# A change to a kernel

A Trainium2 kernel in raw Bass. Each change is traced through the code before it is run; then its result is given, and at the end why.

## The inputs

From the reference program:

~~~python
D_MODEL = 1024
BATCH = 1
SEQ = 256
DEPTH = 2
EPS = 1e-6
D_FF = -(-8 * D_MODEL // (3 * 256)) * 256
POOL_WINDOWS = (2, 4, 8, 16)
POOL_WIDTH = D_MODEL // 2
POOL_GROUP = POOL_WIDTH // len(POOL_WINDOWS)
HGRN_HEADS = 4
HGRN_DK = 128
HGRN_DV = (D_MODEL // 2) // HGRN_HEADS
HGRN_CHUNK = 64
HGRN_KW = HGRN_HEADS * HGRN_DK
HGRN_VW = HGRN_HEADS * HGRN_DV
HYB_IN = POOL_WIDTH + 2 * HGRN_KW + 2 * HGRN_VW
HYB_OUT = POOL_WIDTH + HGRN_VW
DIL_GROUPS = ((128, 1), (512, 4), (2048, 16))
ATT_HEADS_PER_GROUP = 8
ATT_HEAD_DIM = 64
ATT_GROUP_WIDTH = ATT_HEADS_PER_GROUP * ATT_HEAD_DIM
N_ATT_HEADS = len(DIL_GROUPS) * ATT_HEADS_PER_GROUP
ATT_QKV = 3 * len(DIL_GROUPS) * ATT_GROUP_WIDTH
ATT_OUT = ATT_GROUP_WIDTH
REL_BUCKETS = 32
REL_MAX_DIST = 2048
N_HYB = (DEPTH + 1) // 2
N_ATT = DEPTH // 2
D_MIX = D_MODEL
FOX_HEADS = 8
FOX_HEAD_DIM = 64
FOX_WIDTH = FOX_HEADS * FOX_HEAD_DIM
Q_BLOCK = 128
S5_WIDTH = D_MIX - FOX_WIDTH
S5_GROUP = 16
S5_STATE = 64
def setup_inputs(seed=0):
    out = dict(first_inputs(seed))
    for name, value in second_inputs(seed + 1).items():
        if name != "x":
            out[name + "_2"] = value
    return out
def setup_inputs(seed=0):
    import zlib
    import numpy as np
    out = dict(_drawn_inputs(seed))
    spreads = {}
    factors = {'s5_a_re_2': 64.0,
     's5_a_im_2': 33.464,
     's5_log_dt_2': 41.136,
     's5_b_re_2': 40.496,
     's5_b_im_2': 38.424,
     's5_c_re_2': 51.176,
     's5_c_im_2': 43.112,
     's5_b_glu_2': 52.529,
     'mlstm_conv_b_2': 27.375,
     'mlstm_i_bias_2': 36.987,
     'moe_b_group_2': 22.079,
     'moe_b_expert_2': 26.955}
    for name, (base, spread) in spreads.items():
        noise = np.random.default_rng([zlib.crc32(name.encode()), seed]).standard_normal(out[name].shape)
        drawn = base * np.exp(spread * noise) if base else spread * noise
        out[name] = jnp.asarray(drawn.astype(out[name].dtype))
    for name, factor in factors.items():
        out[name] = (out[name] * factor).astype(out[name].dtype)
    return out
~~~

## The kernel

This version passes the check below. Parts that the changes do not touch are left out, as marked.

~~~python
import math
from contextlib import ExitStack
import numpy as np
import concourse.bass as bass
from concourse import mybir
ALU = mybir.AluOpType
ACTF = mybir.ActivationFunctionType
F32 = mybir.dt.float32
F32R = mybir.dt.float32r
I32 = mybir.dt.int32
AX = mybir.AxisListType
P = 128
S = 256
# ... lines 14 to 39 left out
    out, at = {}, 0
# ... lines 41 to 46 left out
CO, CN = offsets(CONST_COLS)
AO, AN = offsets(AUX_COLS)
def weight_plan():
    out, first = [], {}
# ... lines 51 to 55 left out
        for at, count in ranges:
# ... lines 57 to 114 left out
PLAN, FIRST = weight_plan()
# ... lines 116 to 134 left out
    at = 1
# ... lines 136 to 151 left out
        at = last + (4 if p < 5 else 5)
    return step, total, end
ADA_STEP, ADA_TOTAL, ADA_END = ada_plan()
# ... lines 155 to 158 left out
def ada_places():
    piece = {x: n for n, xs in ADA_STEP.items() for x in xs}
    piece.update((x, 22) for x in ADA_BEHIND_LEVELS)
    place, count, before, load = [], [], [], {}
    times, last = {}, {}
    for x in range(96):
# ... lines 165 to 180 left out
        if x >= 20:
            early = piece[x] - (9 if 24 <= x < 28 else 3 if 28 <= x < 32 else 8 if 32 <= x < 40 else 6)
            if 22 <= i < 28:
                early = max(early, FIRST["ffn", 0])
# ... lines 185 to 188 left out
def raw_plan():
    place, count, before = [], [], []
    last, times, near, far = {}, {}, 0, 0
    for n, (_, kind, _, _, _) in enumerate(PLAN):
# ... lines 193 to 207 left out
        self.sem, self.n = sem, 0
class Own:
    def __init__(self, e, sig):
        self.e, self.sig, self.last = e, sig, None
    def __call__(self, ins, sig=None):
        sig = sig or self.sig
# ... lines 214 to 218 left out
        sem, n = u.free
# ... lines 220 to 222 left out
    def wait(self, at=None):
        sem, n = at or self.last
        self.e.wait_ge(sem, n)
class Use:
    def __init__(self, b, fill, free, before, piece):
        self.b, self.fill, self.free, self.before, self.piece = b, fill, free, before, piece
class Ring:
    def __init__(self, base, fill, free):
        self.base, self.fill, self.free = base, fill, free
        size = len(fill)
        self.i, self.filled, self.freed, self.prior, self.uses = 0, [0] * size, [0] * size, [None] * size, {}
    def take(self, tag, piece, k=1, fill=None, free=None):
# ... lines 235 to 237 left out
        before = []
# ... lines 239 to 252 left out
        self.uses[tag] = u
        return u
def v3(ap, n):
    return ap.rearrange("p (a b) -> p a b", a=n)
# ... lines 257 to 260 left out
def wide(ap, n):
    return ap.unsqueeze(2).to_broadcast([ap.shape[0], ap.shape[1], n])
class Region:
    def __init__(self, t, at, end):
        self.t, self.at, self.end = t, at, end
    def take(self, n):
        at = self.at
# ... lines 268 to 270 left out
def build(nc, a, out):
    ctx = ExitStack()
    with ctx:
# ... lines 274 to 281 left out
        def sig(name):
            return Sig(ctx.enter_context(nc.semaphore(name)))
        PSA = ctx.enter_context(nc.psum_tensor("PSA", [P, 2048], F32))
        PSB = ctx.enter_context(nc.psum_tensor("PSB", [P, 2048], F32))
        XT = sb("XT", 2048)
        XH = sb("XH", 2048, F32R)
        XL = sb("XL", 2048, F32R)
        GHF = plain("GHF", 2048)
        GH = sb("GH", 2048, F32R)
        GLF = plain("GLF", 2048)
        GL = sb("GL", 2048, F32R)
# ... lines 293 to 295 left out
        T1 = sb("T1", 2048)
        T2R = rounded("T2R", 2048)
        T2 = sb("T2", 2048)
        RS = sb("RS", 1024)
# ... lines 300 to 303 left out
        AR = sb("AR", ARENA)
        MC = sb("MC", 168)
        SM = sb("SM", 800)
        CT = sb("CT", CN)
# ... lines 308 to 315 left out
        s_hi, s_lo, s_used = sig("s_hi_made"), sig("s_lo_made"), sig("s_piece_used")
# ... lines 317 to 319 left out
        s_xn, s_v, s_y, s_upd, s_fin = (sig(f"s_{n}_made") for n in ("xn", "v", "y", "upd", "fin"))
        s_gh, s_gl = sig("s_gh_made"), sig("s_gl_made")
        ring = Ring(0, [sig(f"s_bank{i}_filled").sem for i in range(4)], [sig(f"s_bank{i}_free").sem for i in range(4)])
# ... lines 323 to 334 left out
        ident, onesd = cst("ident"), cst("onesd")
        xh, xl = v3(XH[:, :], 8), v3(XL[:, :], 8)
        gh, gl = v3(GH[:, :], 8), v3(GL[:, :], 8)
        t2 = v3(T2[:, :], 8)
        junk, diag = T2[:, :], v3(T2[:, 1792:2048], 2)
# ... lines 340 to 342 left out
        st_post, st_pre, st_ln = (MC[:, 96 + 24 * i:120 + 24 * i] for i in range(3))
        def bank(b, lo=0, hi=512, p=P, p0=0):
            t = PSA if b < 4 else PSB
            o = (b % 4) * 512
            return t[p0:p0 + p, o + lo:o + hi]
        def quarter(t, b):
            return t[:, 512 * b:512 * b + 512]
# ... lines 350 to 360 left out
        ends = sorted(list(FIRST.values())[1:] + [len(PLAN)])
        def used(n):
            stage = sum(1 for x in ends if x <= n)
            if n + 1 in ends:
                return s_y.sem, 4 * (stage + 1)
            return s_used.sem, n + 1 - stage
        GLB, at = {}, 0
        for name, n in (("hyb", 3), (("ffn", 0), NF), ("att", 2), (("ffn", 1), NF), ("fox", 4), (("moe", 0), NTURN),
                        ("mls", 3), (("moe", 1), NTURN)):
            GLB[name] = at
            at += n
        STAGE = {n: i for i, n in enumerate(FIRST)}
# ... lines 373 to 376 left out
        w2, w4, w8 = (v3(r.take(4 * 272), 4) for _ in range(3))
        dif, YP = v3(r.take(1024), 4), v3(r.take(1024), 4)
        Qh, Kh, Fh, Sg = (r.take(1024) for _ in range(4))
# ... lines 380 to 384 left out
        ada_at += [AR[:, x:x + 1024] for x in range(2048, 15360, 1024)] + [T1[:, 0:1024]]
# ... lines 386 to 393 left out
        r = Region(AR, 0, ARENA)
        btab = r.take(6144)
        aqf, akf = v3(r.take(3072), 12), v3(r.take(3072), 12)
# ... lines 397 to 403 stand in the diff
        fkf, fvt = v3(r.take(1024), 4), v3(r.take(1024), 2)
        fcf, fcw = r.take(256)[0:8, :], r.take(256)[0:8, :]
        fot = AR[:, r.at + 256:r.at + 1280]
        fSb, fpts = [r.take(256) for _ in range(3)], [r.take(256) for _ in range(2)]
        sC, sS = ([v3(r.take(1024), 4) for _ in range(4)] for _ in range(2))
        s5c = [r.take(16) for _ in range(13)]
# ... lines 410 to 414 left out
        Br, Bi, sGr, sGi = (v3(x, 4) for x in (T1[:, 0:1024], T1[:, 1024:2048], T2[:, 0:1024], T2[:, 1024:2048]))
        sHr, Nn = v3(RS[:, :], 4), v3(ACC[:, :], 4)
        fq_at, fk_at = (tuple(v3(x[:, 1024 * y:1024 * y + 1024], 4) for y in range(2)) for x in (GHF, GLF))
        r = Region(AR, 0, ARENA)
        mqk = [v3(r.take(2048), 8) for _ in range(2)]
        mvt, mog = v3(r.take(2048), 2), v3(r.take(2048), 8)
        mpad, macc = [r.take(260) for _ in range(4)], [r.take(256) for _ in range(4)]
        mlf, mg, mmr, mwk = (r.take(256)[0:8, :] for _ in range(4))
        mSb, mDb = [r.take(256) for _ in range(3)], [r.take(256) for _ in range(2)]
        mpts = [r.take(256) for _ in range(2)]
# ... lines 425 to 427 left out
        eouts = [(r.take(1024), r.take(1024)) for _ in range(3)] + [
            (t[:, 0:1024], t[:, 1024:2048]) for t in (T2R,)]
        eperm_at = r.at
        eperm = [r.take(256) for _ in range(NJOB)]
# ... lines 432 to 434 left out
        epick = [r.take(256) for _ in range(2)]
# ... lines 436 to 452 left out
        r_c, r_zero, r_end, r_base, r_le = (small(4) for _ in range(5))
        r_qq, r_q, r_a, r_tf = v3(small(8), 2), small(2), small(1), small(NJOB)
        etab = [small(8) for _ in range(2)]
        eshare_at = sm_at[0]
        eshare = v4(small(32), 2, 4)
        ecount = [eshare[:, 0, 0, :]] + [small(4) for _ in range(NJOB - 2)] + [eshare[:, 1, 3, :]]
        r_tile, r_job = small(NJOB).bitcast(I32), small(NJOB).bitcast(I32)
        assert sm_at[0] <= 448, sm_at
        mx, den, rd = SM[:, 448:464], SM[:, 464:480], SM[:, 480:496]
# ... lines 462 to 466 left out
        s_neg, s_exp, s_val, s_td = (sig(f"s_{n}_made") for n in ("neg", "exp", "val", "td"))
# ... lines 468 to 472 left out
        s_md, s_msb, s_mg, s_mh = (sig(f"s_{n}_made") for n in ("mdec", "msb", "mg", "mh"))
        s_open = sig("s_gates_open")
        s_rd, s_ra = sig("s_route_dve"), sig("s_route_act")
# ... lines 476 to 481 stand in the diff
        s_mix, s_share, s_ecount = (sig(f"s_{n}_made") for n in ("mix", "share", "ecount"))
        def psb_free(stage):
            if stage == 0:
                return []
            return [(s_xn.sem, 4 * stage)] if stage <= 4 else [(s_v.sem, 4 * (stage - 4))]
        block = ctx.enter_context(nc.Block())
        @block.tensor
        def _(e):
            taken = [0]
            def mm(o, l, r, start, stop, skip=False):
                return e.matmul(o, l, r, start=start, stop=stop, skip_group_check=skip)
            def mm3(o, lh, ll, rh, rl, start, stop):
                e.matmul(o, lh, rh, start=start, stop=False, skip_group_check=True)
                e.matmul(o, lh, rl, start=False, stop=False, skip_group_check=True)
                return e.matmul(o, ll, rh, start=False, stop=stop, skip_group_check=True)
            def use(tag, k=1, of=ring, fill=None, free=None):
                u = of.take(tag, taken[0] - 1, k, fill, free)
# ... lines 499 to 510 stand in the diff
                u = use(("ada", p), 2 if part == 2 else 1, of=ada_ring(p))
                e.wait_ge(s_adastep.sem, ada_count(8 * p + 7))
                if part == 2:
# ... lines 514 to 519 left out
            def piece():
                n = taken[0]
                if n in ADA_TOTAL:
                    ada_total(ADA_TOTAL[n])
                taken[0] += 1
                e.wait_ge(s_lo.sem, n + 1)
                return n, hi_slot(n), lo_slot(n)
            def half_of_features(u, half, stage):
                n, h, l = piece()
                h, l = v3(h, 4), v3(l, 4)
                for f in range(2):
                    for k in range(4):
# ... lines 532 to 534 left out
                        t = mm3(bank(u.b, f * 256, f * 256 + 256), h[:, k, f * P:(f + 1) * P],
# ... lines 536 to 538 left out
            def features(tag, stage, free=None):
                u = use(tag, fill=used(taken[0] + 1), free=free)
                u.piece = taken[0] + 1
# ... lines 542 to 568 left out
            def down(i, made, first, last, bank_of=lambda b: 4 + b):
                n, h, l = piece()
                e.wait_ge(s_gl.sem, made)
                for b in range(4):
                    ts, fs = slice(b // 2 * P, b // 2 * P + P), slice(b % 2 * 512, b % 2 * 512 + 512)
                    t = mm3(bank(bank_of(b)), gh[:, i, ts], gl[:, i, ts], h[:, fs], l[:, fs], first, last)
                    if last:
                        t.then_inc(s_y.sem, 1)
                if not last:
                    t.then_inc(s_used.sem, 1)
            def down_by_tiles(rows, made, last, bank_of=lambda b: 4 + b, first=False):
                ps = []
                for m in range(2):
                    ts = slice(m * P, m * P + P)
                    for x, i in enumerate(rows):
                        end = last and x == len(rows) - 1
                        if m == 0:
                            ps.append(piece())
                            e.wait_ge(s_gl.sem, made[x])
                        n, h, l = ps[x]
                        for half in range(2):
                            fs = slice(half * 512, half * 512 + 512)
                            t = mm3(bank(bank_of(2 * m + half)), gh[:, i, ts], gl[:, i, ts], h[:, fs], l[:, fs],
                                    first and x == 0, end)
                            if end:
                                t.then_inc(s_y.sem, 1)
                        if m and not end:
                            t.then_inc(s_used.sem, 1)
            def into_features(stage, src, by, ready, each=1):
                st = STAGE[stage]
                for j in range(8):
                    o = j % each * 256
                    if o == 0:
                        u = use(("tp", st, j), free=(s_t2.sem, 8 * st + j + each))
                    if j % 4 == 0:
                        e.wait_ge(*ready[j // 4])
                    for m in range(2):
                        to, part = bank(u.b, o + m * P, o + m * P + P), src[:, m * 1024 + j * P:m * 1024 + j * P + P]
                        t = e.transpose(to, part, ident) if by is None else mm(to, part, by[m], True, True)
                    if j % each == each - 1:
                        t.then_inc(u.fill[0], 1)
            def into_features_by_tiles(st, by, ready, between):
                us = [use(("tp", st, j), free=(s_t2.sem, 8 * st + j + 2)) for j in range(0, 8, 2)]
                for m in range(2):
                    e.wait_ge(*ready[m])
                    for j in range(8):
                        o, at = j % 2 * 256 + m * P, m * 1024 + j * P
                        to, part = bank(us[j // 2].b, o, o + P), XT[:, at:at + P]
                        t = e.transpose(to, part, ident) if by is None else mm(to, part, by[:, m, :], True, True)
                        if m and j % 2:
                            t.then_inc(us[j // 2].fill[0], 1)
                    if m == 0:
                        for _ in range(between):
                            mm(bank(4, 0, 256), ident, cst("hm", 0, 256), True, True)
            def pre(n):
# ... lines 624 to 630 stand in the diff
                    e.wait_ge(sem, n)
            def layer_norm(k):
                st = STAGE[STAGES[5 + k]]
                for m in range(2):
                    each = 2 if m else 4
                    for j in range(0, 8, each):
                        u = use(("tp", st, m, j),
# ... lines 638 to 640 left out
                        for x in range(each):
                            at = m * 1024 + (j + x) * P
                            t = mm(bank(u.b, x * P, x * P + P), T1[:, at:at + P], ediag[:, m, :], True, True)
                        t.then_inc(u.fill[0], 1)
                    if m == 0:
                        e.wait_ge(s_ta.sem, 8 * k + 4)
                        for _ in range(4):
                            mm(bank(5, 0, 256), ident, cst("hm", 0, 256), True, True)
            def layer_norm_and_logits(k):
                l = k // 2
                st = STAGE["moe", l]
                wr = v3(par("wr", l * 160, 160), 8)
                for m in range(2):
                    each = 4 if k and m == 0 else 2
                    for j in range(0, 8, each):
                        u = use(("tp", st, m, j),
# ... lines 657 to 659 left out
                        for x in range(each):
                            at = m * 1024 + (j + x) * P
                            t = mm(bank(u.b, x * P, x * P + P), T1[:, at:at + P], diag[:, m, :], True, True)
# ... lines 663 to 680 left out
            def turn_out(stage, src, tiles):
                us = [use((stage, "tf", f), free=(s_gl.sem, GLB[stage] + f // 2 + 1)) for f in range(0, 4, 2)]
                for m in range(2):
                    e.wait_ge(s_ot.sem, tiles + m + 1)
                    for f in range(4):
                        u = us[f // 2]
                        t = e.transpose(bank(u.b, f % 2 * 256 + m * P, f % 2 * 256 + m * P + P),
                                        src[:, m * 512 + f * P:m * 512 + (f + 1) * P], ident)
                        if m and f % 2:
                            t.then_inc(u.fill[0], 1)
# ... lines 691 to 773 left out
            u = use("rb", 2, free=(s_yh.sem, 1))
# ... lines 775 to 784 left out
            def gated(stage, n, aside):
                for i in range(n + 1):
# ... lines 787 to 791 left out
                    if i:
                        if i == 1:
                            aside(-1)
                            wait_sums_read(STAGE[stage])
# ... lines 796 to 801 left out
            def bias_rows(at):
                if at == 4:
                    u = use("brow")
# ... lines 805 to 809 left out
            def att_project(kind, x, g):
                if kind == "v":
                    tokens(("v", x, g))
                else:
                    column((kind, x, g), "att")
            def att_scores(i):
# ... lines 816 to 820 left out
                u = use(("as", i), 2)
# ... lines 822 to 827 left out
            def att_value(i):
                h, qt = divmod(i, 2)
                n = 3 * (qt + 1)
                if i % 8 == 0:
                    e.wait_ge(*ring.uses["v", i // 8, 2].free)
                e.wait_ge(*pring.uses["pt", i].free)
# ... lines 834 to 840 stand in the diff
                for g in range(3):
                    att_project(kind, 0, g)
# ... lines 843 to 863 stand in the diff
                                                  (27, lambda r, i: v4(blk, 2, 4)[:, r, i, :]))):
                    if at == where:
                        e.wait_ge(s_s5b.sem, 1 + k)
                        for r in range(2):
                            u = use(("s5t", k, r))
                            for i in range(4):
                                t = e.transpose(bank(u.b, i * P, i * P + P), src(r, i), ident)
                            t.then_inc(u.fill[0], 1)
            gated(("ffn", 1), NF, s5_blocks)
            into_features_by_tiles(STAGE["fox"], None, [(s_xn.sem, 14), (s_xn.sem, 16)], 9)
            u = use("fgate")
            e.wait_ge(s_foxg.sem, 16)
            for k in range(8):
                e.wait_ge(s_t2.sem, 8 * STAGE["fox"] + k + 1)
                t = mm(bank(u.b, 0, 256, p=8), foxg[:, k, :], t2[:, k, :], k == 0, k == 7)
            t.then_inc(u.fill[0], 1)
            def s5_in(i):
                for pair in range(2):
                    us = [use(("s5b", i, 2 * pair + x)) for x in range(2)]
                    for r in range(2):
                        for x, u in enumerate(us):
                            rows = slice(64 * pair + 32 * x, 64 * pair + 32 * x + 32)
# ... lines 886 to 888 left out
            def s5_out(i):
                u = use(("s5y", i))
# ... lines 891 to 896 left out
            def fox_value(i):
# ... lines 898 to 902 left out
                t.then_inc(s_val.sem, 1)
# ... lines 904 to 914 left out
            wait_sums_read(STAGE["fox"])
            e.wait_ge(s_rows.sem, 4)
            def fox_scores(i):
# ... lines 918 to 921 left out
                u = use(("fs", i), free=(s_exp.sem, 16 + i + 1))
                mm(bank(u.b, n - P, n), ident, cst("causal"), True, False, skip=True)
# ... lines 924 to 927 left out
            for i in range(18):
# ... lines 929 to 936 left out
                if 1 <= i <= 16:
                    turn(16 + i - 1, fSb[(i - 1) % 3], (i - 1) % 2 + 1, (s_exp.sem, 16 + i))
                if i == 0:
                    features(("fq", 1), "fox")
                if i == 2:
                    features(("fk", 1), "fox")
                if i == 5:
                    tokens(("fv", 1))
# ... lines 945 to 951 stand in the diff
                    for f in range(2):
                        for k in ks:
                            ff = 2 * s + f
# ... lines 955 to 958 left out
            for s in range(2):
                down(s, GLB["fox"] + 1, s == 0, False)
            us = [use(("glu", s)) for s in range(2)]
# ... lines 962 to 964 left out
            down(2, GLB["fox"] + 2, False, False)
            s5_out(3)
            down(3, GLB["fox"] + 2, False, False)
            e.wait_ge(s_ys.sem, 2)
            gate_units(us, [3])
            down_by_tiles(range(4, 8), [GLB["fox"] + 3 + x // 2 for x in range(4)], True)
            layer_norm_and_logits(0)
            def ranks(l):
                busy(2)
                u = use((("moe", l), "ranks"))
# ... lines 975 to 981 left out
            def gather(l, tile):
                u = use((("moe", l), "in", tile), 2, free=(s_xlj.sem, 4 * l + 2 * tile + 2))
# ... lines 984 to 998 left out
            def moe(l):
# ... lines 1000 to 1017 left out
                def turn_product(i):
                    u = use((stage, "turned", i), free=(s_gl.sem, GLB[stage] + i + 1))
# ... lines 1020 to 1023 left out
                def expert_down(i):
                    j, x = divmod(i, 4)
                    if x == 0:
                        wait_sums_read(STAGE[stage])
                        if j >= 2:
                            e.wait_ge(s_eol.sem, 2 * NJOB * l + 2 * j - 2)
                    for kk in range(2):
                        n, h, lo = piece()
                        e.wait_ge(s_gl.sem, GLB[stage] + i + 1)
                        g = 2 * (i % 2) + kk
                        for half in range(2):
                            fs = slice(512 * half, 512 * half + 512)
# ... lines 1036 to 1041 left out
                def open_back(b):
                    use((stage, "back", b), fill=(s_y.sem, 4 * STAGE[stage] + b + 1),
                        free=(s_v.sem, 4 * (2 * l + 1) + b + 1))
                def put_back(b, jobs):
# ... lines 1046 to 1051 left out
                    if j == NJOB - 1:
                        t.then_inc(s_y.sem, 1)
# ... lines 1054 to 1091 left out
            u = use("mgate", free=(s_mg.sem, 2))
            e.wait_ge(s_mlsg.sem, 64)
            for k in range(8):
                e.wait_ge(s_t2.sem, 8 * STAGE["mls"] + k + 1)
# ... lines 1096 to 1117 left out
            def mls_value(i):
# ... lines 1119 to 1129 left out
                t.then_inc(s_val.sem, 1)
# ... lines 1131 to 1139 left out
            wait_sums_read(STAGE["mls"])
            def mls_sums(b):
                return ring.uses["mdown", b].b
            for i in range(18):
                if i < 16:
                    mls_scores(i)
                if i == 16:
                    for b in range(4):
                        use(("mdown", b), fill=(s_y.sem, 4 * STAGE["mls"] + b + 1), free=(s_v.sem, 8 + b + 1))
# ... lines 1149 to 1163 left out
        def _(e):
            A = Own(e, s_act)
            high, known = [0], [0]
            def act(o, i, f, bias=0.0, scale=1.0, accum=None):
                if accum is None:
                    return e.activation(o, i, f, bias=bias, scale=scale)
                return e.activation(o, i, f, bias=bias, scale=scale, accum_out=accum)
            def hi_to(n):
                while high[0] <= min(n, KNOWN[known[0]]):
                    m = high[0]
                    high[0] += 1
                    e.wait_ge(s_raw[RAW_PLACE[m]].sem, 16 * RAW_COUNT[m])
                    if m >= NSPLIT:
                        sem, k = used(m - NSPLIT)
                        e.wait_ge(sem, k)
                    A(e.copy(hi_slot(m), raw_slot(m)), s_hi)
            def filled(u):
                if u.piece >= 0:
                    hi_to(u.piece + LOOK)
                e.wait_ge(*u.fill)
            def stage_done(stage, j):
                hi_to(ends[STAGE[stage]] - 1 + LOOK)
                e.wait_ge(s_y.sem, 4 * STAGE[stage] + j + 1)
            def square(out, src, sum_, bias=0.0):
                A(act(out, src, ACTF.Square, bias=bias, scale=1.0 / 32.0, accum=sum_), s_sq)
# ... lines 1189 to 1191 left out
                A(act(t2[:, j, :], bank(u.b, j % 2 * 256, j % 2 * 256 + 256), ACTF.Identity, bias=bias, scale=scale),
                  s_t2)
            def pre(n):
                for b in range(4):
                    if n:
                        e.wait_ge(s_xn.sem, 4 * (n - 1) + b + 1)
                    square(bank(4 + b) if n else quarter(junk, b), quarter(XT, b), st_pre[:, b:b + 1])
                shift, sc = MC[:, n * 24:n * 24 + 8], MC[:, n * 24 + 8:n * 24 + 16]
                if n == 0:
                    hi_to(0)
                e.wait_ge(*(ring if n else pring).uses["ada", ADA_PARTS.index((n, 0))].free)
                for j in range(8):
                    if n == 0 and j == 4:
                        hi_to(1)
                    keep_features(n, j, sc[:, j:j + 1], shift[:, j:j + 1])
            def post(n, stage):
                for b in range(4):
# ... lines 1209 to 1215 stand in the diff
                def squares(m):
                    e.wait_ge(s_mu.sem, 2 * k + m + 1)
                    square(PSB[:, m * 1024:m * 1024 + 1024], XT[:, m * 1024:m * 1024 + 1024], st_ln[:, 8 + m:9 + m],
# ... lines 1219 to 1238 left out
            def keep_turned(i, n, dst, val):
                u = pring.uses["pt", i]
                filled(u)
                if i % 16 >= 2:
                    e.wait_ge(s_val.sem, val)
                o = (u.b - 4) * 512
                e.copy(dst[:, 0:n * P], PSB[:, o:o + n * P]).then_inc(u.free[0], 1)
            def high_out(stage):
                for f in range(0, 4, 2):
                    u = ring.uses[stage, "tf", f]
                    filled(u)
                    A(e.copy(gh[:, f:f + 2, :], v3(bank(u.b), 2)), s_gh)
# ... lines 1251 to 1284 left out
            A.frees(e.copy(A2, v3(bank(u.b), 4)), u)
            u = ring.uses["o"]
            filled(u)
            A(act(T1[:, 0:1024], PSA[:, u.b * 512:u.b * 512 + 1024], ACTF.Square), s_sqh)
            hi_to(ring.uses["rb"].piece + LOOK)
            e.wait_ge(s_yh.sem, 1)
            for x in (4, 6):
                A(e.copy(gh[:, x:x + 2, :], v3(YH, 4)[:, x - 4:x - 2, :]), s_gh)
            post(0, "hyb")
            pre(1)
            def gate(stage, i):
                u = ring.uses[stage, "g", i]
                filled(u)
                if i >= 2:
                    e.wait_ge(s_gl.sem, GLB[stage] + i - 1)
                A.frees(act(tmps[STAGE[stage]][i % 2], v3(bank(u.b), 2), ACTF.Silu), u)
            def high_of(stage, i):
                u = ring.uses[stage, "u", i]
                hi_to(u.piece + LOOK)
# ... lines 1304 to 1307 left out
                A(e.copy(gh[:, 2 * (i % 2):2 * (i % 2) + 2, :], tmps[STAGE[stage]][i % 2]), s_gh)
            for i in range(NF):
                gate(("ffn", 0), i)
                high_of(("ffn", 0), i)
            post(1, ("ffn", 0))
            pre(2)
            def query(p, g):
# ... lines 1315 to 1320 stand in the diff
                if i < 16:
                    h, qt = divmod(i, 2)
                    c = 8 * qt + h
                    hi_to(ring.uses["as", i].piece + LOOK)
                    sbf = aSb[i % 3][:, 0:3 * P * (qt + 1)]
                    e.wait_ge(s_neg.sem, i + 1)
                    A(act(sbf, sbf, ACTF.Exp, bias=mx[:, c:c + 1], accum=den[:, c:c + 1]), s_exp)
                for kind, p, g in ATT_BESIDE.get(i, ()):
                    if kind == "q":
# ... lines 1330 to 1336 stand in the diff
            half = cst("half", 0, 1)
            for i in range(NF):
                gate(("ffn", 1), i)
# ... lines 1340 to 1349 left out
                for k, where, dst in ((0, 5, BT), (1, 9, CTt)):
                    if i == where:
                        for r in range(2):
# ... lines 1353 to 1355 left out
                            A.frees(e.copy(dst[r], v3(bank(u.b), 4)), u)
# ... lines 1357 to 1364 left out
            for x in (GHF, GLF):
                A(act(v3(x[:, :], 16), ident.unsqueeze(1).to_broadcast([P, 16, P]), ACTF.Copy, scale=0.0))
# ... lines 1367 to 1597 left out
        def _(e):
# ... lines 1599 to 1605 left out
            def stt(o, i, s, j, op0, op1):
                return e.scalar_tensor_tensor(out=o, in0=i, scalar=s, in1=j, op0=op0, op1=op1)
            def tt(o, i, j, op):
                return e.tensor_tensor(o, i, j, op)
# ... lines 1610 to 1613 left out
            def lo_to(n):
                while low[0] <= min(n, KNOWN[known[0]]):
                    m = low[0]
                    low[0] += 1
                    e.wait_ge(s_hi.sem, m + 1)
                    V(tt(lo_slot(m), raw_slot(m), hi_slot(m).bitcast(F32), ALU.subtract), s_lo)
                    for x in ADA_STEP.get(m, ()):
                        ada_step(x)
                    if m in ADA_END:
                        ada_end(ADA_END[m])
                    for g in meanwhile:
                        next(g, None)
# ... lines 1626 to 1629 left out
            def stage_done(stage, j):
                lo_to(ends[STAGE[stage]] - 2 + LOOK)
                e.wait_ge(s_y.sem, 4 * STAGE[stage] + j + 1)
# ... lines 1633 to 1642 left out
            def ada_end(p):
# ... lines 1644 to 1646 left out
                if part == 2:
                    e.wait_ge(s_gate.sem, 48 * (n + 1))
                    V.wait()
                    ps, o = (PSA if u.b < 4 else PSB), u.b % 4 * 512
# ... lines 1651 to 1698 left out
            def negated_root(st, m, made):
                v, y, t = (st[:, x + m:x + m + 1] for x in (12, 14, 16))
                e.wait_ge(s_sq.sem, made)
                V(stt(v, st[:, 2 * m:2 * m + 1], 1e-6, st[:, 2 * m + 1:2 * m + 2], ALU.add, ALU.add))
                rsqrt_column(v, y, t, -1)
                return y
            def diagonals(y):
                V.wait()
                for m in range(2):
                    V(ts(diag[:, m, :], ident, y[:, m:m + 1], None, ALU.mult), s_diag)
# ... lines 1709 to 1718 left out
            def pre(n):
                for m in range(2):
                    y = negated_root(st_pre, m, 8 * n + 2 + 2 * m)
                    V.wait()
                    V(ts(diag[:, m, :], ident, y, -1.0, ALU.mult, ALU.mult), s_diag)
                split_features(n)
            def post(n, stage):
                V.wait()
                for m in range(2):
# ... lines 1728 to 1734 stand in the diff
                        V(stt(quarter(XT, b), quarter(T1, b), y, quarter(XT, b), ALU.mult, ALU.add), s_xn)
                if n == 3:
                    lo_to(ends[n] - 1 + LOOK)
                    split_features(4)
            def normed(k, y):
                e.wait_ge(s_lnrow.sem, 32 * (k + 1))
                for m in range(2):
                    tile = slice(m * 1024, m * 1024 + 1024)
                    V(stt(XT[:, tile], T1[:, tile], y[:, m:m + 1], ln_g, ALU.mult, ALU.mult))
                    yield
                    V.wait()
                    V(tt(XT[:, tile], XT[:, tile], ln_b, ALU.add), s_upd if m else s_upa)
                    yield
            def residual(k, b):
                sums = st_ln[:, 0:4]
                e.wait_ge(s_y.sem, 4 * (4 + k) + b + 1)
                ps = bank(ring.uses[("moe", k // 2), "back", b].b if k % 2 else ring.uses["mdown", b].b if k else 4 + b)
                V(e.scalar_tensor_tensor(out=quarter(XT, b), in0=quarter(XT, b), scalar=DN_ALPHA, in1=ps,
# ... lines 1753 to 1760 left out
            def layer_norm_by_tiles(k):
                lo_to(ends[4 + k] - 1 + LOOK)
# ... lines 1763 to 1806 left out
            def low_of(made, a_, b_, src):
                e.wait_ge(s_gh.sem, made)
                V(tt(gl[:, a_:b_, :], src, gh[:, a_:b_, :].bitcast(F32), ALU.subtract), s_gl)
# ... lines 1810 to 1921 left out
            for k, x in enumerate((4, 6)):
                low_of(2 + k, x, x + 2, v3(YH, 4)[:, x - 4:x - 2, :])
            post(0, "hyb")
            pre(1)
            def product(stage, i):
# ... lines 1927 to 1929 left out
                tmp = tmps[STAGE[stage]][i % 2]
                V.frees(tt(tmp, tmp, v3(bank(u.b), 2), ALU.mult), u)
            def low_of_product(stage, i):
                low_of(GLB[stage] + i + 1, 2 * (i % 2), 2 * (i % 2) + 2, tmps[STAGE[stage]][i % 2])
# ... lines 1934 to 1947 left out
            def normalize_out(o_, units):
                for qt in range(2):
                    e.wait_ge(s_exp.sem, units - 1 + qt)
                    V(e.reciprocal(rd[:, 8 * qt:8 * qt + 8], den[:, 8 * qt:8 * qt + 8]))
                    e.wait_ge(s_val.sem, units - 1 + qt)
# ... lines 1953 to 1958 stand in the diff
                    filled(u)
                    low_of(GLB[stage] + f // 2 + 1, f, f + 2, v3(bank(u.b), 2))
            def key_or_value(kind, x, g):
# ... lines 1962 to 1965 left out
                else:
                    c = g * 512 + x * 256
                    V.frees(e.tensor_copy(avt[:, :, c:c + 256], v3(bank(u.b), 2)), u)
# ... lines 1969 to 1972 left out
            for i in range(16):
# ... lines 1974 to 1982 left out
                V.frees(tt(v3(sbf, 3), v3(PSA[:, at:at + 3 * n], 3), bias_of(h, n), ALU.add), u)
                V.wait()
                V(e.tensor_reduce(mx[:, c:c + 1], sbf, AX.X, ALU.max, negate=True), s_neg)
# ... lines 1986 to 1993 stand in the diff
                c1 = 6.28125
                c2 = 0.0019350051879882812
                c3 = TWO_PI - c1 - c2
# ... lines 1997 to 2000 left out
                for c in (c1, c2, c3):
                    V.wait()
                    V(stt(x, n, -c, x, ALU.mult, ALU.add))
                V.wait()
                V(ts(x, x, 3.1415925, -3.1415925, ALU.min, ALU.max), s_s5d)
            def angles():
# ... lines 2007 to 2010 left out
                for i in range(4):
# ... lines 2012 to 2021 left out
                    for c in (c1, c2, c3):
                        V.wait()
                        V(stt(x, n, -c, x, ALU.mult, ALU.add))
# ... lines 2025 to 2234 left out
                V(ts(r_tile, cst("tt", 0, NJOB), r_a, None, ALU.is_gt))
# ... lines 2236 to 2279 left out
                    V(ts(epick[tile][:, m * P:m * P + P], cst("tt", 0, P), r_q[:, m:m + 1], -float(P * tile),
                         ALU.subtract, ALU.is_equal), s_pick)
# ... lines 2282 to 2300 left out
            def moe(l):
                stage = ("moe", l)
                route(l)
                for i in range(NTURN + 1):
                    j, x = divmod(i, 4)
                    if i:
                        u = ring.uses[stage, "turned", i - 1]
                        filled(u)
                        e.wait_ge(s_gh.sem, GLB[stage] + i)
# ... lines 2310 to 2372 left out
            def heads_out(h):
                e.wait_ge(s_val.sem, 32 + 2 * h + 4)
# ... lines 2375 to 2415 left out
        def _(e):
            G = Own(e, s_pool)
            e.wait_ge(s_y.sem, 12)
            G(e.memset(blk, 0.0), s_s5p)
        @block.sync
        def _(e):
            def load_raw(n):
# ... lines 2423 to 2426 left out
                if kind in "mn" and n == FIRST["moe", at[0]] + NRAW:
                    e.wait_ge(s_y.sem, 4 * STAGE["moe", at[0]])
# ... lines 2429 to 2454 left out
            def load_ada(x):
# ... lines 2456 to 2463 left out
                elif i == 29:
                    e.wait_ge(s_gh.sem, 1)
                elif i >= 22:
                    e.wait_ge(s_y.sem, 4)
# ... lines 2468 to 2489 left out
            for m in range(2):
                e.dma_start(XT[:, m * 1024:(m + 1) * 1024], a["x"][m * P:(m + 1) * P, :]).then_inc(s_x.sem, 16)
# ... lines 2492 to 2503 left out
            for n in range(len(PLAN)):
# ... lines 2505 to 2507 left out
                if n + NRAW == FIRST["ffn", 0] + 6:
                    e.wait_ge(s_y.sem, 4)
# ... lines 2510 to 2517 left out
                if n + NRAW == FIRST["fox"] - 8:
                    e.wait_ge(s_y.sem, 12)
# ... lines 2520 to 2525 left out
                if n + NRAW == FIRST["fox"] + 23:
                    e.wait_ge(s_val.sem, 32)
# ... lines 2528 to 2534 left out
            for b in range(4):
                e.wait_ge(s_fin.sem, b + 1)
                e.dma_start(out[b // 2 * P:b // 2 * P + P, b % 2 * 512:b % 2 * 512 + 512], quarter(XT, b)).then_inc(
# ... lines 2538 to 2543 left out
        at, n = CO[name]
# ... lines 2545 to 2588 left out
        at, n = PO[name]
# ... lines 2590 to 2616 left out
    at = AO["relb"][0]
# ... lines 2618 to 2636 left out
~~~

## The check

Each version is built for the chip and then run in the instruction-level simulator with its race detector on. The run must end, and the outputs must be finite and agree with the reference within bounds. A version can fail by a data race, a semaphore race, a deadlock, NaN or inf, wrong values, a read of memory that it has not written, or a refusal by the build. The simulator fills memory that was never written with NaN and refuses most reads of bytes that still belong to an earlier tile. The race detector takes semaphore waits and drains, with what follows from them, as order. Queue order serves between TensorE's matmuls and transposes, except in the row-tile case below; on another engine it does not order a compute instruction's write after an earlier compute instruction's read, whatever the distance. It also counts as data races, when nothing orders them, two engines on one PSUM bank and 32-partition quadrant, reads included; two matmuls from different row tiles of one tiling mode into one bank and quadrant; and two Pool instructions in which different Q7 cores both read or both write the same 16 partitions, the cores being counted from each operand's start partition. A wait on an engine's compute instruction covers its earlier compute instructions. Most reads of SBUF or PSUM bytes last written under another tensor's name are refused, padding included.

## Change 1, to the kernel above

~~~diff
--- before.py
+++ after.py
@@ -397,7 +397,7 @@
         avt = v3(r.take(3072), 2)
         apts = [T2[:, 768:1536], r.take(768)]
         aSb = [T1[:, 0:768], T1[:, 768:1536], T2[:, 0:768]]
-        aot = T1[:, 768:1792]
+        aot = GHF[:, 1024:2048]
         r = Region(AR, 0, ARENA)
         YS, fqf, fuf = (v3(r.take(1024), 4) for _ in range(3))
         glu = [v3(AR[:, r.at + 1024 * x:r.at + 1024 * x + 1024], 2) for x in range(2)]
@@ -476,6 +476,7 @@
         s_s5r = sig("s_s5_read")
         s_ot, s_rx, s_glum, s_em = (sig(f"s_{n}_made") for n in ("ot", "route", "glum", "em"))
         s_eol = sig("s_eout_low_made")
+        s_heads = sig("s_heads_turned")
         s_ta, s_lg, s_upa = (sig(f"s_{n}_made") for n in ("first_t2", "logits", "first_upd"))
         s_oh, s_gam, s_pick, s_xhj, s_xlj = (sig(f"s_{n}_made") for n in ("onehot", "groups", "pick", "xhj", "xlj"))
         s_sil, s_acc, s_eout, s_xp = (sig(f"s_{n}_made") for n in ("sil", "acc", "eout", "xp"))
@@ -499,12 +500,12 @@
                 for sem, n in u.before:
                     e.wait_ge(sem, n)
                 return u
-            def busy(count):
+            def busy(count, b=None):
                 prior = ring.prior[ring.i]
-                if prior:
+                if prior and b is None:
                     e.wait_ge(*prior)
                 for _ in range(count):
-                    mm(bank(ring.base + ring.i, 0, 256), ident, CT[:, 0:256], True, True)
+                    mm(bank(ring.base + ring.i if b is None else b, 0, 256), ident, CT[:, 0:256], True, True)
             def ada_total(p):
                 n, part = ADA_PARTS[p]
                 acc = accs[p == 1]
@@ -624,7 +625,7 @@
                 if n == 0:
                     into_features(STAGES[n], XT, (diag[:, 0, :], diag[:, 1, :]), [(s_diag.sem, 2)] * 2, 2)
                     return
-                busy(13)
+                busy(13, 4 if n == 3 else None)
                 into_features_by_tiles(n, diag, [(s_diag.sem, 2 * n + m + 1) for m in range(2)], 0)
             def wait_sums_read(stage):
                 for sem, n in psb_free(stage):
@@ -834,7 +835,8 @@
                 for x in range(n):
                     g, kt = divmod(x, qt + 1)
                     c = g * 512 + h * 64
-                    t = mm(bank(4 + qt, h * 64, h * 64 + 64), apts[i % 2][:, x * P:(x + 1) * P], avt[:, kt, c:c + 64],
+                    o = qt * 256 + h % 4 * 64
+                    t = mm(bank(4 + h // 4, o, o + 64), apts[i % 2][:, x * P:(x + 1) * P], avt[:, kt, c:c + 64],
                            x == 0, x == n - 1)
                 t.then_inc(s_val.sem, 1)
             for kind in ("q", "k"):
@@ -843,21 +845,50 @@
             for g in range(3):
                 att_project("v", 0, g)
             wait_sums_read(STAGE["att"])
+            def turn_heads(g):
+                if g:
+                    e.wait_ge(s_gl.sem, GLB["att"] + 1)
+                for m in range(2):
+                    e.wait_ge(s_ot.sem, 2 * g + m + 1)
+                    for f in range(2):
+                        at = m * 512 + (2 * g + f) * P
+                        t = e.transpose(bank(4, f * 256 + m * P, f * 256 + m * P + P), aot[:, at:at + P], ident)
+                t.then_inc(s_heads.sem, 1)
+            def att_sums(b):
+                return ring.uses["adown", b].b
+            early = []
+            def early_rows(m, x):
+                if not early:
+                    early.extend(piece() for _ in range(2))
+                    e.wait_ge(s_gl.sem, GLB["att"] + 1)
+                if x == 0:
+                    for b in (2 * m, 2 * m + 1):
+                        use(("adown", b), fill=(s_y.sem, 4 * STAGE["att"] + b + 1), free=(s_xn.sem, 8 + b + 1))
+                n, h, l = early[x]
+                for half in range(2):
+                    fs, ts = slice(half * 512, half * 512 + 512), slice(m * P, m * P + P)
+                    t = mm3(bank(att_sums(2 * m + half)), gh[:, x, ts], gl[:, x, ts], h[:, fs], l[:, fs], x == 0, False)
+                if m:
+                    t.then_inc(s_used.sem, 1)
             for i in range(18):
                 if i < 16:
                     att_scores(i)
-                if i >= 15:
-                    busy(3 if i == 16 else 2)
                 if i >= 2:
                     att_value(i - 2)
                 for x in ATT_BESIDE.get(i, ()):
                     att_project(*x)
+                if i == 16:
+                    early_rows(0, 0)
                 if 1 <= i <= 16:
                     turn(i - 1, aSb[(i - 1) % 3], 3 * ((i - 1) % 2 + 1), (s_exp.sem, i))
-            busy(3)
-            turn_out("att", aot, 0)
-            busy(2)
-            down_by_tiles(range(4), [GLB["att"] + s // 2 + 1 for s in range(4)], True, first=True)
+                if i == 13:
+                    turn_heads(0)
+                if i == 16:
+                    early_rows(0, 1)
+            early_rows(1, 0)
+            turn_heads(1)
+            early_rows(1, 1)
+            down_by_tiles(range(2, 4), [GLB["att"] + 2] * 2, True, att_sums)
             pre(3)
             def s5_blocks(at):
                 for k, (where, src) in enumerate(((15, lambda r, i: blk[:, r * 512 + i * P:r * 512 + i * P + P]),
@@ -945,7 +976,7 @@
                 if i in (3, 9, 15):
                     s5_out((i - 3) // 6)
             busy(3)
-            turn_out("fox", fot, 2)
+            turn_out("fox", fot, 4)
             busy(4)
             def gate_units(us, ks):
                 for s, u in enumerate(us):
@@ -1209,7 +1240,7 @@
                     if b % 2 == 0:
                         hi_to(ends[n] + b)
                     e.wait_ge(s_y.sem, 4 * n + b + 1)
-                    square(quarter(junk, b), bank(4 + b), st_post[:, b:b + 1])
+                    square(quarter(junk, b), bank(ring.uses["adown", b].b if n == 2 else 4 + b), st_post[:, b:b + 1])
             def layer_norm_by_tiles(k):
                 hi_to(ends[4 + k] - 1 + LOOK)
                 st = STAGE[STAGES[5 + k]] if k < 3 else None
@@ -1315,6 +1346,9 @@
                 u = ring.uses["q", p, g]
                 filled(u)
                 A.frees(act(aqf[:, g * 4 + p, :], bank(u.b, 0, 256), ACTF.Copy, scale=0.125), u)
+            def high_heads(g):
+                e.wait_ge(s_heads.sem, g + 1)
+                A(e.copy(gh[:, 2 * g:2 * g + 2, :], v3(bank(4), 2)), s_gh)
             for g in range(3):
                 query(0, g)
             for i in range(17):
@@ -1330,7 +1364,11 @@
                         query(p, g)
                 if i:
                     keep_turned(i - 1, 3 * ((i - 1) % 2 + 1), apts[(i - 1) % 2], i - 2)
-            high_out("att")
+                if i == 13:
+                    hi_to(ends[2] - 1)
+                if i == 14:
+                    high_heads(0)
+            high_heads(1)
             post(2, "att")
             pre(3)
             s_dt, s_mag, s_th, s_nn, s_cs, s_sn = s5c[0:6]
@@ -1728,7 +1766,8 @@
                     lo_to(ends[n] + m)
                     for b in (2 * m, 2 * m + 1):
                         e.wait_ge(s_sq.sem, 8 * n + 4 + b + 1)
-                        V(stt(quarter(T1, b), bank(4 + b), -1.0, quarter(RS, b % 2), ALU.mult, ALU.mult))
+                        ps = bank(ring.uses["adown", b].b if n == 2 else 4 + b)
+                        V(stt(quarter(T1, b), ps, -1.0, quarter(RS, b % 2), ALU.mult, ALU.mult))
                     y = negated_root(st_post, m, 8 * n + 6 + 2 * m)
                     V.wait()
                     for b in (2 * m, 2 * m + 1):
@@ -1953,6 +1992,17 @@
                     V.wait()
                     V(tt(v3(o_[:, qt * 512:(qt + 1) * 512], 8), v3(bank(4 + qt), 8),
                          wide(rd[:, 8 * qt:8 * qt + 8], 64), ALU.mult), s_ot)
+            def normalize_heads(g):
+                for qt in range(2):
+                    at = slice(8 * qt + 4 * g, 8 * qt + 4 * g + 4)
+                    e.wait_ge(s_exp.sem, 8 * g + 7 + qt)
+                    V(e.reciprocal(rd[:, at], den[:, at]))
+                    e.wait_ge(s_val.sem, 8 * g + 8)
+                    V.wait()
+                    V(tt(v3(aot[:, qt * 512 + g * 256:qt * 512 + g * 256 + 256], 4), v3(bank(4 + g, qt * 256, qt * 256 + 256), 4),
+                         wide(rd[:, at], 64), ALU.mult), s_ot)
+            def low_heads(g):
+                low_of(GLB["att"] + g + 1, 2 * g, 2 * g + 2, v3(bank(4), 2))
             def low_out(stage):
                 for f in range(0, 4, 2):
                     u = ring.uses[stage, "tf", f]
@@ -1986,8 +2036,14 @@
                 for kind, x, g in ATT_BESIDE.get(i, ()):
                     if kind != "q":
                         key_or_value(kind, x, g)
-            normalize_out(aot, 16)
-            low_out("att")
+                if i == 11:
+                    normalize_heads(0)
+                if i == 13:
+                    lo_to(ends[2] - 1)
+                if i == 14:
+                    low_heads(0)
+            normalize_heads(1)
+            low_heads(1)
             post(2, "att")
             pre(3)
             def reduce_angle(x, n):
~~~

### Trace

1. The hunks in order:
   - `aot` moves from T1 to `GHF[:, 1024:2048]`.
   - A new semaphore `s_heads` is added.
   - `busy` gains a fixed-bank argument, and with it skips the prior wait.
   - `pre(3)` on TensorE calls `busy(13, 4)`.
   - `att_value` puts heads 0-3 in bank 4 and heads 4-7 in bank 5.
   - `turn_heads`, `att_sums` and `early_rows` replace `turn_out` and part of `down_by_tiles`, and the sums move to ring banks under the tags `("adown", b)`.
   - Fox `turn_out` waits from `s_ot` 4.
   - ScalarE and VectorE `post` read the adown banks when n == 2.
   - `high_heads`, `normalize_heads` and `low_heads` are added, with `hi_to`/`lo_to(ends[2] - 1)` at i = 13.

2. Value layout. For i = 0 (h 0, qt 0) the output is bank 4, columns 0:64. For i = 7 (h 3, qt 1), o = 256 + 192 = 448, bank 4. For i = 15 (h 7, qt 1) it is bank 5, columns 448:512. `normalize_heads(g)` reads `bank(4 + g, qt * 256, ...)`, 256 columns as four heads of 64, and `den` columns `8 * qt + 4 * g` onward match `c = 8 * qt + h`. Its waits are `s_exp` 7, 8 with `s_val` 8 for g = 0, and 15, 16 with 16 for g = 1. Units 0-7 and 0-15 are covered.

3. `aot` indices. The write covers `qt * 512 + g * 256`, 256 wide. The read is at `m * 512 + (2 * g + f) * P`, the same columns. Both use the name GHF. Even if GHF shares bytes with GH (the allocation helper is left out), columns 1024:2048 are feature rows 4-7, and attention uses rows 0-3 of `gh`. The hyb use of rows 4-7 ended before `s_y` reached 4. No conflict shows.

4. Does `turn_heads(0)` write bank 4 while VectorE still reads it? With m = 0 it waits only for `s_ot` 1, and f = 1 writes columns 256:384, which VectorE's qt = 1 multiply reads. In the same trip i = 13, however, `turn(12, ..., (s_exp.sem, 13))` comes first. Exp 13 waits `s_neg` 13, which VectorE signals at i = 12, after `normalize_heads(0)` at i = 11. A wait on an engine's compute instruction covers its earlier compute instructions, so both reads are done. Closed by that chain.

5. `turn_heads(1)` rewrites bank 4. It first waits `s_gl` at `GLB["att"] + 1`. That increment is VectorE's read of bank 4, which itself waited `s_gh` for ScalarE's read. VectorE's qt = 1 multiply for g = 1 is on bank 5, so m = 0 may overlap it. `s_ot` now reaches 4 in attention, and fox waits 5 and 6. Consistent.

6. `early_rows`. The first call takes two pieces at i = 16. Row 0 has start true for each m, row 1 has start false, and `down_by_tiles(range(2, 4), ..., att_sums)` continues with first false. Each of the four sums has its own ring bank, so one group's start cannot clear another's bits. The Trainium skill's PSUM page says start clears the whole bank on the written quadrants. `s_used` gets 1 + 1 from `early_rows(1, x)` and 1 from row 2, three as before. `s_y` gets 4, ending at 12.

7. Could the splitting deadlock? `hi_to(ends[2] - 1)` at i = 13 needs the slots of the last four pieces. The old `down_by_tiles(range(4), ...)` already held four pieces through its m = 0 pass, so at least four slots exist. `turn(15)` is issued after two early pieces are taken. If `turn` tags its use the normal way, `filled` in `keep_turned(15)` reaches `ends[2] - 3 + LOOK`, while the early pieces are freed only after `att_value(15)`. `LOOK`, `NSPLIT` and the body of `turn` are left out, so this cannot be decided and stays a minor doubt.

8. The ring after the change. adown banks are freed at `s_xn` 8 + b + 1, that is 9 to 12, the values `post(2)` signals on VectorE after its reads. ScalarE's square of each bank is waited on through `s_sq` before VectorE reads it. The `("tp", 3, j)` uses wait on those frees. The readers in both `post` functions take the new banks.

9. The fixed-bank `busy(13, 4)`. TensorE runs `mm(bank(4, 0, 256), ident, CT[:, 0:256], True, True)` thirteen times with no wait of its own. Does it meet the last readers of bank 4? `high_heads(1)` and `low_heads(1)` read it, and `down_by_tiles` waited `s_gl` at GLB + 2 before its rows, so both reads are finished. That side closes.

10. Who touches bank 4 next? ScalarE's `pre(3)` runs `e.wait_ge(s_xn.sem, 4 * (n - 1) + b + 1)`, with n = 3 and b = 0 giving 9. It then runs `square(bank(4 + b) if n else ..., quarter(XT, b), ...)`, a write of all 512 columns of bank 4. What must precede it?
    - `s_xn` 9 is VectorE's update of quarter 0, which follows `s_sq` counts and `s_y`.
    - ScalarE's own `post(2)` waits `s_y` 9 to 12.
    - `s_y` 12 is attached to the last product of `down_by_tiles`, which stands before the thirteen dummies on the TensorE queue.

11. Does any later TensorE signal reach ScalarE before that write? The dummies carry no increment. The next TensorE signals come from `into_features_by_tiles`, which first waits `s_diag` 7. VectorE makes that diagonal from the root of the pre squares, which are the very ScalarE writes in question. `hi_to(ends[2] + b)` in `post` waits at most for `used` of pieces already taken, the last of which is `s_y` 12. So nothing places the dummies before the square. In the other direction, TensorE waits for nothing of ScalarE's `pre` before the dummies, because the fixed-bank form skips `prior` and the next wait comes after them.

12. Did the old form have this overlap? It wrote `bank(ring.base + ring.i)` with ring base 0, in PSA, while ScalarE's squares went to PSB banks 4-7. The change moves the dummies onto bank 4, where all 128 partitions and columns 0:256 are shared. By the Trainium skill's PSUM page, a TensorE write and a ScalarE write in one bank and quadrant at once is a collision, and only a semaphore guard separates them. The page's in-order rule for matmuls says nothing across engines.

13. Weighing. Layout, counts and head turning hold together, and the step 7 doubt rests on unseen constants. The missing order between `busy(13, 4)` and ScalarE's square into bank 4 exists on every schedule, because a detector working from semaphore order finds no path either way. The forecast is a data race on PSUM bank 4 at the start of `pre(3)`.

Verdict before the run: it fails with a data race (chance of passing: 10 in 100).

### Result

The version failed with a data race.

~~~text
PsumBankConflict: PSUM bank conflict (core 0): Activation WRITE(PSB) and the earlier PE WRITE(PSB) both use PSUM bank 4, partitions 0-31, and nothing orders them: the earlier instruction is PE instruction #3310 and engine Activation is only synchronized with PE instructions through #3298.
Prior Instruction I-3796 :  PE Matmult out=[dt.float32@PSB_set:[[2048, 128], [1, 256]]] in=[dt.float32@CT_set:[[1558, 128], [1, 256]], dt.float32@CT_set:[[1558, 128], [1, 128]]] start_tensor_calc=True stop_tensor_calc=True tile_size=(128, 128) tile_position=(0, 0) 
Current Instruction I-10484 : ACT Activation wait:S[s_xn_made]>=9 out=[dt.float32@PSB_set:[[2048, 128], [1, 512]], dt.float32@MC_set+120:[[168, 128], [1, 1]]] in=[dt.float32@XT_set:[[2048, 128], [1, 512]], 0, 0.03125, 0] func=ActivationFunctionType.Square  update:S[s_sq_made]++1
~~~

## Trying a fix

Steps 9 to 12 found it. The PE write with `CT_set` as input is a `busy(13, 4)` dummy; the Activation write is the `pre(3)` square waiting for `s_xn_made` 9. ScalarE is synchronized only through PE #3298, short of #3310. The last dummy needs a signal ScalarE awaits.

~~~diff
--- before.py
+++ after.py
@@ -506,5 +506,6 @@
                     e.wait_ge(*prior)
                 for _ in range(count):
-                    mm(bank(ring.base + ring.i if b is None else b, 0, 256), ident, CT[:, 0:256], True, True)
+                    t = mm(bank(ring.base + ring.i if b is None else b, 0, 256), ident, CT[:, 0:256], True, True)
+                return t
             def ada_total(p):
                 n, part = ADA_PARTS[p]
@@ -626,5 +627,7 @@
                     into_features(STAGES[n], XT, (diag[:, 0, :], diag[:, 1, :]), [(s_diag.sem, 2)] * 2, 2)
                     return
-                busy(13, 4 if n == 3 else None)
+                t = busy(13, 4 if n == 3 else None)
+                if n == 3:
+                    t.then_inc(s_heads.sem, 1)
                 into_features_by_tiles(n, diag, [(s_diag.sem, 2 * n + m + 1) for m in range(2)], 0)
             def wait_sums_read(stage):
@@ -1227,4 +1230,6 @@
                     if n:
                         e.wait_ge(s_xn.sem, 4 * (n - 1) + b + 1)
+                    if n == 3 and b == 0:
+                        e.wait_ge(s_heads.sem, 3)
                     square(bank(4 + b) if n else quarter(junk, b), quarter(XT, b), st_pre[:, b:b + 1])
                 shift, sc = MC[:, n * 24:n * 24 + 8], MC[:, n * 24 + 8:n * 24 + 16]
~~~

`s_heads` reaches 2 in `turn_heads`, so the last dummy makes it 3, and the wait puts all thirteen before ScalarE's first square. The dummies wait for nothing from `pre(3)`, so no cycle arises; the third increment follows the two that `high_heads(1)` counts, on the same queue. The remaining risk is a later fault hidden so far, such as a left-out count of `s_ot` or something in the fox stage. That weighs little. Chance of passing: 85 in 100.

The patched version passed the check.

The run confirms that the wait for `s_heads` 3 orders the dummies before the square, and that no further fault shows in the check; on a chip the patched version was not run. The patch cures the fault and keeps the fixed bank. It gives up the overlap of the dummies with `pre(3)`'s squares, those on banks 5 to 7 included. Another place is `busy(13)` on a ring bank, at the cost of that part of the change; that form was not run with the new ring uses, and its wait rests on the left-out body of `take`.

## Why change 1 failed

The deciding rule is on the Trainium skill's PSUM page: two engines on one bank and quadrant need a semaphore between them. Before the change the dummies went to a ring bank in PSA, while the squares used banks 4-7 in PSB, so the two shared no bank. By that page an overlap on a chip raises `PSUM_COLLISION`, status 1004, and mostly drops the ScalarE write. This kernel on a chip: not run.

The trace in hindsight. Steps 9 to 12 decided it, and they hold. Recounted: `s_diag` 2 * 3 + 0 + 1 = 7, `s_y` 4 * 2 + 4 = 12, adown frees 8 + b + 1 = 9 to 12.

The doubt of step 7 about a deadlock through `LOOK` is settled for the simulator: the patched version keeps those lines and ran to its end. Step 8's claim on the `("tp", 3, j)` uses rested on the left-out body of `take`, and step 11's on `hi_to` on the left-out `NSPLIT`; the #3298 in the message supports the latter.

To carry over. When filler matmuls are moved to a fixed PSUM bank, look up the accesses by other engines to that bank, in the quadrants that the fillers write, on both sides of them. The earlier ones must be ordered before the first filler. For the next one, check that some semaphore increment on the last filler, on a later TensorE compute instruction or on a later TensorE drain reaches it, directly or through other waits; waits on the real products before the fillers do not cover them.
